# A change to a kernel

A Trainium2 kernel in raw Bass. Each change is traced through the code before it is run; then its result is given, and at the end why.

## The inputs

From the reference program:

~~~python
D_MODEL = 1024
BATCH = 1
SEQ = 1024
DEPTH = 1
NORM_EPS = 1e-6
RWKV_HEAD = 64
RWKV_HEADS = 8
RWKV_DIM = RWKV_HEADS * RWKV_HEAD
DECAY_LORA = 64
ICLR_LORA = 64
GATE_LORA = 160
GN_EPS = 64e-5
MLA_HEADS = 8
Q_LORA = 256
KV_LORA = 128
NOPE_DIM = 64
ROPE_DIM = 32
V_DIM = 64
ROPE_THETA = 10000.0
Q_BLOCK = 128
D_FF = 4 * D_MODEL
RWKV_SIZES = (RWKV_DIM, RWKV_DIM, RWKV_DIM, DECAY_LORA, ICLR_LORA, GATE_LORA)
RWKV_COLS = 3 * RWKV_DIM + DECAY_LORA + ICLR_LORA + GATE_LORA
IN_SIZES = (RWKV_COLS, Q_LORA, KV_LORA, ROPE_DIM, D_MODEL, D_MODEL)
IN_COLS = RWKV_COLS + Q_LORA + KV_LORA + ROPE_DIM + 2 * D_MODEL
kernel_name = 'hybrid_rwkv7_mla_gated_block'
_drawn_inputs = setup_inputs
def setup_inputs(seed: int = 0) -> dict:
    key = jax.random.key(seed)
    ks = jax.random.split(key, 32)
    f32 = jnp.float32
    L = DEPTH
    def nrm(k, shape, scale):
        return jax.random.normal(k, shape, f32) * scale
    def gain(k, shape):
        return 1.0 + 0.05 * jax.random.normal(k, shape, f32)
    return {
        'x': jax.random.normal(ks[0], (BATCH, SEQ, D_MODEL), f32),
        'positions': jnp.broadcast_to(jnp.arange(SEQ, dtype=jnp.int32)[None, :], (BATCH, SEQ)),
        'norm_mix': gain(ks[1], (L, D_MODEL)),
        'w_in': nrm(ks[2], (L, D_MODEL, IN_COLS), D_MODEL ** -0.5),
        'mu_shift': jax.random.uniform(ks[3], (L, RWKV_COLS), f32, 0.0, 1.0),
        'w0': jax.random.uniform(ks[4], (L, RWKV_DIM), f32, -6.0, 1.0),
        'w_up': nrm(ks[5], (L, DECAY_LORA, RWKV_DIM), 0.5 * DECAY_LORA ** -0.5),
        'a0': nrm(ks[6], (L, RWKV_DIM), 0.5),
        'a_up': nrm(ks[7], (L, ICLR_LORA, RWKV_DIM), 0.5 * ICLR_LORA ** -0.5),
        'g_up': nrm(ks[8], (L, GATE_LORA, RWKV_DIM), GATE_LORA ** -0.5),
        'k_k': 0.85 + 0.05 * jax.random.normal(ks[9], (L, RWKV_DIM), f32),
        'k_a': gain(ks[10], (L, RWKV_DIM)),
        'r_k': nrm(ks[11], (L, RWKV_HEADS, RWKV_HEAD), 0.1),
        'ln_w': gain(ks[12], (L, RWKV_DIM)),
        'ln_b': nrm(ks[13], (L, RWKV_DIM), 0.02),
        'w_o_rwkv': nrm(ks[14], (L, RWKV_DIM, D_MODEL), RWKV_DIM ** -0.5),
        'q_norm': gain(ks[15], (L, Q_LORA)),
        'w_uq': nrm(ks[16], (L, Q_LORA, MLA_HEADS * (NOPE_DIM + ROPE_DIM)), Q_LORA ** -0.5),
        'kv_norm': gain(ks[17], (L, KV_LORA)),
        'w_ukv': nrm(ks[18], (L, KV_LORA, MLA_HEADS * (NOPE_DIM + V_DIM)), KV_LORA ** -0.5),
        'w_o_mla': nrm(ks[19], (L, MLA_HEADS * V_DIM, D_MODEL), (MLA_HEADS * V_DIM) ** -0.5),
        'w_out': nrm(ks[20], (L, D_MODEL, D_MODEL), D_MODEL ** -0.5),
        'norm_ffn': gain(ks[21], (L, D_MODEL)),
        'w_ff_up': nrm(ks[22], (L, D_MODEL, D_FF), D_MODEL ** -0.5),
        'w_ff_down': nrm(ks[23], (L, D_FF, D_MODEL), D_FF ** -0.5),
        'norm_final': gain(ks[24], (D_MODEL,)),
    }
def setup_inputs(seed=0):
    import zlib
    import numpy as np
    out = dict(_drawn_inputs(seed))
    spreads = {}
    factors = {'w_up': 7.22,
     'k_k': 29.616,
     'k_a': 3.076,
     'ln_w': 17.054,
     'ln_b': 40.959,
     'q_norm': 8.0,
     'kv_norm': 8.0,
     'norm_ffn': 3.563,
     'r_k': 3.512}
    for name, (base, spread) in spreads.items():
        noise = np.random.default_rng([zlib.crc32(name.encode()), seed]).standard_normal(out[name].shape)
        drawn = base * np.exp(spread * noise) if base else spread * noise
        out[name] = jnp.asarray(drawn.astype(out[name].dtype))
    for name, factor in factors.items():
        out[name] = (out[name] * factor).astype(out[name].dtype)
    return out
~~~

## The kernel

This version passes the check below. Parts that the changes do not touch are left out, as marked.

~~~python
import numpy as np
import concourse.bass as bass
from concourse import mybir
from contextlib import ExitStack
F32, F32R, I32 = mybir.dt.float32, mybir.dt.float32r, mybir.dt.int32
ALU = mybir.AluOpType
ACT = mybir.ActivationFunctionType
AXX = mybir.AxisListType.X
P = 128
T, D, FF = 1024, 1024, 4096
NT, KD, NF = T // P, D // P, FF // P
HALF = 512
NH = 8
# ... lines 14 to 17 left out
RWKV_COLS = 3 * RD + 64 + 64 + LORA_G
NRC = -(-RWKV_COLS // P)
QL, KVL, ROPE, NOPE, VD = 256, 128, 32, 64, 64
CC = QL + KVL + ROPE
QH = NOPE + ROPE
GATE0 = RWKV_COLS + CC
# ... lines 24 to 29 left out
DECAY = float(np.exp(-0.5))
NORM_EPS, GN_EPS = 1e-6, 64e-5
SM_SCALE = float(QH) ** -0.5
# ... lines 33 to 42 left out
WINDOWS = [("z", 12), ("z", 0), ("z", 4), ("z", 8), ("z", 13), ("z", 1), ("z", 5), ("z", 9), ("g", 2),
# ... lines 44 to 50 left out
def shifted(w):
    return sum(kind == "z" for kind, _ in WINDOWS[:w + 1])
def stored_gates(w):
    return sum(kind == "g" for kind, _ in WINDOWS[w % 2:w + 1:2])
TAIL = WINDOWS.index(("z", NRC - 1))
# ... lines 56 to 58 left out
def stored_late(w):
    return sum(2 * TAIL_STORES if m == NRC - 1 else 2 for kind, m in WINDOWS[:w] if kind == "z" and m > 3 * RC)
# ... lines 61 to 73 stand in the diff
TWO_PI = (6.28125, 0.0019350051879882812, 3.01991598e-07)
def halves(u):
    return 1 if u // NH < 4 else 2
groups = halves
# ... lines 78 to 84 left out
        self.sem, self.base, self.n = sem, 0, 0
# ... lines 86 to 95 left out
class Again:
    def __init__(self, sem, start):
        self.sem, self.start = sem, start
    def __call__(self, n):
        return self.sem, self.start + n
# ... lines 101 to 127 left out
NS = NG // 2
# ... lines 129 to 137 left out
def program(nc, a, out):
    ctx = ExitStack()
    top = {}
    def place(at_kb, *tensors):
        with ExitStack() as here:
            if at_kb:
                here.enter_context(nc.sbuf_tensor(f"gap{len(top)}", [P, int(at_kb * KB)], F32))
            got = [here.enter_context(nc.sbuf_tensor(n, s, t)) for n, s, t in tensors]
        used = at_kb + sum(int(np.prod(s[1:])) for _, s, _ in tensors) / KB
        top[tensors[0][0]] = used
        assert used <= 207, (tensors[0][0], used)
        return got
    def sem(name):
        return ctx.enter_context(nc.semaphore(name))
    with ctx:
# ... lines 153 to 166 left out
        uq_raw, ukv_raw = place(187, ("uq_raw", [P, 2, NH * QH], F32), ("ukv_raw", [P, NH * P], F32))
# ... lines 168 to 171 left out
        uq_hi, uq_lo, ukv_hi, ukv_lo = place(
            75, ("uq_hi", [P, 2, T], F32R), ("uq_lo", [P, 2, T], F32R),
            ("ukv_hi", [P, 2, NH * NOPE], F32R), ("ukv_lo", [P, 2, NH * NOPE], F32R))
        ew_raw, ew_hi, ew_lo, ez, cosn, sinn = place(
            99, ("ew_raw", [P, KD, P], F32), ("ew_hi", [P, KD, P], F32R), ("ew_lo", [P, KD, P], F32R), ("ez", [P, T], F32),
# ... lines 177 to 183 stand in the diff
        fw_raw, fw_hi = place(179, ("fw_raw", [P, KD, P], F32), ("fw_hi", [P, KD, P], F32R))
        fz, fw_lo = place(179, ("fz", [P, T], F32)) + place(203, ("fw_lo", [P, KD, P], F32R))
# ... lines 186 to 252 left out
        for w, at in (("A11", 179), ("A22", 183), ("A12", 59), ("S3", 63), ("S2", 67), ("S1", 187), ("S4", 191)):
# ... lines 254 to 270 left out
        xlast = [x[:, 0:4, t1] for x in hT]
        wsm, = place(119, ("wsm", [P, HALF], F32))
# ... lines 273 to 278 stand in the diff
        l21_dram = nc.dram_tensor("l21_spill", [RC, 2, BL, NT * 2 * BL], F32)
        x_dram = nc.dram_tensor("x_spill", [NT * NH, 2, 2, BL, BL], F32)
        z_dram = nc.dram_tensor("z_spill", [NT * NH, 2, BL, BL], F32)
        v_dram = nc.dram_tensor("v_spill", [RC, P, T], F32)
        g_dram = nc.dram_tensor("g_spill", [P, 2, T], F32)
        gt_dram = nc.dram_tensor("g_tail_spill", [2, TW, T], F32)
        r_dram = nc.dram_tensor("r_spill", [NT, NH, P], F32)
        o_dram = nc.dram_tensor("o_spill", [P, 4, T], F32)
        gate_dram = nc.dram_tensor("gate_spill", [2 * KD, P, T], F32)
        ps = [ctx.enter_context(nc.psum_tensor(f"bank{i}", [P, 512], F32)) for i in range(8)]
        s_x = [sem(f"tile_or_slot_loaded{i}") for i in range(NT)]
        s_vec = sem("vectors_loaded")
        s_const = sem("constants_made")
# ... lines 292 to 299 left out
        s_wc = sem("wc_and_early_gate_weights_loaded")
# ... lines 301 to 303 left out
        s_ce = sem("c_and_early_gates_evacuated")
        s_pos = sem("positions_loaded")
        s_posf = sem("positions_float")
        s_tb = sem("rope_tables_made")
        s_sin = sem("angles_and_sines")
        s_css = sem("c_squares")
        s_crt = sem("c_roots")
        s_cn = sem("c_normed")
        s_ct = sem("tables_and_c_transposed")
        s_cth = sem("cT_hi_done")
        s_ctl = sem("cT_lo_done")
        s_u = sem("up_weights_loaded")
        s_uh = sem("up_hi_done")
        s_ul = sem("up_lo_done")
        s_kr = sem("k_rope_rotated_then_evacuated")
        s_qp = sem("qkv_projected")
# ... lines 320 to 326 stand in the diff
        s_ex = sem("exp_done")
        s_pt = sem("probs_transposed")
# ... lines 329 to 337 left out
        s_cst2 = sem("masks_made")
# ... lines 339 to 425 left out
        s_xc = sem("f_sums")
        s_acc = sem("down_added")
# ... lines 428 to 433 stand in the diff
        s_tp = Again(s_rsum, 2)
        s_ua = [Again(s_x[6 + b], 16) for b in range(2)]
        s_ub = [Again(s_w[b], 224) for b in range(2)]
        s_ws = Again(s_ex, 96)
        s_uph, s_upl = Again(s_uh, 3 + KD), Again(s_ul, 3 + KD)
        s_kept = {1: Again(s_gs[0], 112), 2: Again(s_gs[1], 96), 3: Again(s_spv, 64), 4: Again(s_spg, 16 * G_STORES), 5: Again(s_ls, 192),
                6: Again(s_xst, 32), 7: Again(s_zz, 128)}
        s_ld = [Again(s_x[b], 160) for b in range(2)]
        s_hx01 = (Again(s_or, 16), Again(s_ln, 32))
# ... lines 443 to 447 left out
        dch, ach, pch = Chain(sem("dve_chain")), Chain(sem("act_chain")), Chain(sem("pool_chain"))
        x_d = a["x"][0].rearrange("(i p) d -> i p d", p=P)
        win = a["w_in"][0].rearrange("(k p) n -> p k n", p=P)
# ... lines 451 to 454 left out
        def uq_parts(dst, src):
# ... lines 456 to 458 left out
            half = ROPE // 2
# ... lines 460 to 473 left out
        with nc.Block() as block:
            @block.sync
            def _(sp):
                sp.dma_start(posi[0:NT, :], a["positions"][0].rearrange("(i p) -> i p", p=P)).then_inc(s_pos, 16)
                for i in range(4):
                    sp.dma_start(xt[:, i, :], x_d[i]).then_inc(s_x[i], 16)
                sp.dma_start(wc_raw[:], win[:, :, RWKV_COLS:RWKV_COLS + CC]).then_inc(s_wc, 16)
# ... lines 481 to 487 left out
                sp.dma_start(uq_raw[:], a["w_uq"][0].rearrange("(k p) n -> p k n", p=P)).then_inc(s_u, 16)
                sp.dma_start(ukv_raw[:], a["w_ukv"][0]).then_inc(s_u, 16)
                sp.dma_start(wau[0:64, :], a["w_up"][0]).then_inc(s_wau, 16)
                sp.dma_start(wau[64:128, :], a["a_up"][0]).then_inc(s_wau, 16)
                def load_w(w):
                    kind, n = WINDOWS[w]
                    col = n * P + (GATE0 if kind == "g" else 0)
                    sp.dma_start(w_raw[:, w % 2], win[:, :, col:col + P]).then_inc(s_w[w % 2], 16)
                def store_chunk(w):
                    kind, n = WINDOWS[w]
                    if kind == "g":
                        sp.wait_ge(s_ze, 2 * w + 2)
                        sp.dma_start(gate_dram[n], zbuf[:, w % 2, 1:T + 1]).then_inc(s_gs[w % 2], 16)
# ... lines 501 to 509 left out
                    elif 2 * RC <= n < 3 * RC:
# ... lines 511 to 514 left out
                        sp.dma_start(vT[:, i0:i1, c, :], v_dram[c].rearrange("p (i t) -> p i t", t=P)[:, i0:i1, :]).then_inc(s_v, 16)
                sp.wait_ge(s_wc, 16)
                sp.wait_ge(s_tr, 2 * KD)
# ... lines 518 to 539 stand in the diff
                for w in range(NW + 1):
                    if w + 2 < NW:
                        if w == TAIL:
# ... lines 543 to 553 left out
                    if w == 1:
                        sp.wait_ge(s_ce, NT + 6)
                        sp.dma_start(gate_dram[KD], fz[:]).then_inc(s_eg, 16)
# ... lines 557 to 605 left out
                def load_gates(n, b):
                    for w in range(2):
                        sp.dma_start(sgate[b][:, w, :], gate_dram[bass.ds(n + w * KD, 1)].rearrange("o p t -> p (o t)")).then_inc(s_x[2 + b], 16)
# ... lines 609 to 665 left out
                def store_sum(i, g):
                    sp.wait_ge(*(s_xc, 5 * g + (6, 1, 2, 5, 7).index(i) + 1))
# ... lines 668 to 744 left out
            def _(pool):
                pch(pool, nc.gpsimd.memset(small[:, 250:251], NORM_EPS))
                pch(pool, nc.gpsimd.memset(ident[:], 0.0))
                nc.gpsimd.affine_select(out=ident[:], in_=ident[:], compare_op=ALU.not_equal, fill=1.0, base=0,
                                        pattern=[[-1, P]], channel_multiplier=1).then_inc(s_const, 1)
                for j in range(ROPE // 2):
                    ins = nc.gpsimd.memset(invf[:, j:j + 1], float(INV_FREQ[j]))
                ins.then_inc(s_const, 1)
                pch(pool, nc.gpsimd.memset(cneg[:], 0.0))
                nc.gpsimd.affine_select(out=cneg[:], in_=cneg[:], compare_op=ALU.is_ge, fill=NEG, base=0,
                                        pattern=[[-1, P]], channel_multiplier=1).then_inc(s_cst2, 1)
# ... lines 756 to 762 left out
                pool.wait_ge(s_sin, 4)
                pool.wait_ge(s_wcl, KD)
                nc.gpsimd.tensor_scalar(cosn[:], cosv[:].unsqueeze(2).to_broadcast([P, NT, NH, 16]), 1.0, 0.0, ALU.mult, ALU.add)
                for w, sign in enumerate((-1.0, 1.0)):
                    ins = nc.gpsimd.tensor_scalar(sinn[:, :, :, w, :], sinv[:].unsqueeze(2).to_broadcast([P, NT, NH // 2, 16]),
                                                  sign, 0.0, ALU.mult, ALU.add)
                ins.then_inc(s_tb, 1)
                pool.wait_ge(s_ce, NT)
                flat = [rope_t[:, j, :, :] for j in range(4)]
                rotate(cnat[:, :, QL + KVL:QL + KVL + 16], cnat[:, :, QL + KVL + 16:CC], kr[:, :, 0:16], kr[:, :, 16:32],
                       cosv[:], sinv[:], flat).then_inc(s_kr, 1)
                pool.wait_ge(s_kr, 1)
                for k in range(4):
# ... lines 776 to 789 stand in the diff
                pool.wait_ge(s_pre, 4 * RC)
                pch(pool, nc.gpsimd.memset(cmask[:, 1, :], 1.0))
# ... lines 792 to 795 left out
                for r in (0, CH):
                    for w, kind in enumerate((1, 0, 1)):
                        ins = nc.gpsimd.tensor_scalar(cm3[r:r + CH, w * CH:(w + 1) * CH], cmask[r:r + CH, 1, kind * P + r:kind * P + r + CH],
# ... lines 799 to 875 left out
            def _(act):
                act.wait_ge(s_const, 1)
# ... lines 878 to 887 left out
                def uT_high(n):
# ... lines 889 to 891 left out
                    nc.scalar.activation(uT[0][:, k, g * HALF:(g + 1) * HALF], ps[n % 4][:], ACT.Copy,
                                         scale=vcol[:, c:c + 1]).then_inc(s_hi, 1)
# ... lines 894 to 908 left out
                act.wait_ge(s_wc, 16)
# ... lines 910 to 920 left out
                def take_c(i):
                    act.wait_ge(s_cp, i + 1)
                    nc.scalar.activation(cnat[:, i, :], ps[4 + i % 2][:, 0:CC], ACT.Copy).then_inc(s_ce, 1)
                    act.wait_ge(s_ce, i + 1)
                    if i:
                        act.wait_ge(s_css, 2 * i)
                    nc.scalar.activation(cjunk[:, 0:QL], cnat[:, i, 0:QL], ACT.Square,
                                         accum_out=small[:, 32 + i:33 + i]).then_inc(s_css, 1)
                    nc.scalar.activation(cjunk[:, QL:QL + KVL], cnat[:, i, QL:QL + KVL], ACT.Square,
                                         accum_out=small[:, 40 + i:41 + i]).then_inc(s_css, 1)
                def root_c(g):
                    act.wait_ge(s_crt, 2 * g + 1)
                    nc.scalar.activation(of_half(small[:, 64:80], g), of_half(small[:, 48:64], g), ACT.Sqrt).then_inc(s_crt, 1)
# ... lines 934 to 937 left out
                def cT_high(g):
                    for c in range(3):
                        act.wait_ge(s_ct, TABLES + 5 * g + c + 1)
                        v = (VAT["q_norm"] + c) if c < 2 else VAT["kv_norm"]
                        nc.scalar.activation(cT[0][:, c, g * HALF:(g + 1) * HALF], ps[c_bank(g, c)][:], ACT.Copy,
                                             scale=vcol[:, v:v + 1]).then_inc(s_cth, 1)
                take_c(0)
                act.wait_ge(s_sin, 1)
                nc.scalar.activation(sinv[:], ang[:], ACT.Sin).then_inc(s_sin, 1)
                nc.scalar.activation(cosv[:], ang[:], ACT.Sin, scale=0.5).then_inc(s_sin, 1)
# ... lines 948 to 954 left out
                act.wait_ge(s_u, 32)
                round_uq(0)
                round_uq(1)
                nc.scalar.activation(ukv_hi[:].rearrange("p w (h c) -> p h w c", c=NOPE),
                                     ukv_raw[:].rearrange("p (h w c) -> p h w c", w=2, c=NOPE), ACT.Copy).then_inc(s_uh, 1)
                take_c(4)
                act.wait_ge(s_wc, 32)
# ... lines 962 to 968 left out
                for g in range(2):
                    act.wait_ge(s_cp, NT + g + 1)
# ... lines 971 to 984 stand in the diff
                def round_fill(n):
                    act.wait_ge(s_wc, 16 * (3 + n))
                    act.wait_ge(s_cp, NT + 2 + 2 * n)
                    nc.scalar.activation(fw_hi[:], fw_raw[:], ACT.Copy).then_inc(s_wch, 1)
                def evac_fill(n, g, bank, func):
                    act.wait_ge(s_cp, NT + 3 + 2 * n + g)
                    act.wait_ge(s_wcl, KD + 2 + n)
# ... lines 992 to 998 stand in the diff
                        round_fill(1)
                    i, h = u // NH, u % NH
                    n = (i + 1) * P
                    act.wait_ge(s_mx, u + 1)
                    if u >= 2:
                        act.wait_ge(s_pt, pt_of(u - 2) + groups(u - 2))
# ... lines 1005 to 1014 stand in the diff
                evac_second(act, NT * NH - 1)
                def round_w(w):
# ... lines 1017 to 1021 left out
                def evac_chunk(w):
                    kind, slot = WINDOWS[w][0], w % 2
# ... lines 1024 to 1034 left out
                    for g in range(2):
# ... lines 1036 to 1043 left out
                        nc.scalar.activation(zbuf[:, slot, 1 + g * HALF:1 + (g + 1) * HALF], ps[2 * slot + g][:],
                                             ACT.Copy if kind == "z" else ACT.Sigmoid).then_inc(s_ze, 1)
# ... lines 1046 to 1056 left out
                def sigmoids(c):
                    col = lambda name: vcol[:, VAT[name] + c:VAT[name] + c + 1]
                    for g in range(2):
                        act.wait_ge(s_pre, 4 * c + (g + 1))
                        nc.scalar.activation(cum[:, g * HALF:(g + 1) * HALF], ps[4 + g][:], ACT.Sigmoid,
                                             bias=col("w0")).then_inc(s_sg, 1)
                    if c:
                        act.wait_ge(s_rk, c)
                    for g in range(2):
                        act.wait_ge(s_pre, 4 * c + (g + 3))
                        nc.scalar.activation(iclr[:, g * HALF:(g + 1) * HALF], ps[6 + g][:], ACT.Sigmoid,
                                             bias=col("a0")).then_inc(s_sg, 1)
                def square_k(c):
                    act.wait_ge(s_sh, shifted(r_window(c) + 1))
                    nc.scalar.activation(rn[:], zk[:, c, :], ACT.Square,
                                         scale=vcol[:, VAT["k_k"] + c:VAT["k_k"] + c + 1]).then_inc(s_sq, 1)
                def decays(c):
# ... lines 1074 to 1078 left out
                    nc.scalar.activation(edec[:, :, 1:CH + 1], cum[:].rearrange("p (n t) -> p n t", t=CH), ACT.Exp,
                                         scale=-DECAY).then_inc(s_e, 1)
                    nc.scalar.activation(einv[:], cum[:], ACT.Exp, scale=DECAY).then_inc(s_e, 1)
                    nc.scalar.activation(lam[:, c, :], cum[:].rearrange("p (n t) -> p t n", t=CH)[:, CH - 1, :],
                                         ACT.Exp, scale=-DECAY).then_inc(s_e, 1)
# ... lines 1084 to 1293 left out
                def root_h(i):
# ... lines 1295 to 1298 left out
                    nc.scalar.activation(small[:, 16 + i:17 + i], small[:, i:i + 1], ACT.Sqrt,
                                         bias=small[:, 109:110] if last else small[:, 250:251], scale=1.0 / D).then_inc(s_rt, 1)
# ... lines 1301 to 1394 left out
                def final_root(n, i):
                    act.wait_ge(s_ss, 2 * NT + n + 2)
                    bias = small[:, 250:251] if i < NT - 1 else small[:, 104:105]
                    if i == NT - 1:
                        act.wait_ge(s_fir, 2)
                    nc.scalar.activation(small[:, 72 + n:73 + n], small[:, 32 + n:33 + n], ACT.Sqrt, bias=bias, scale=1.0 / D).then_inc(s_rt, 1)
# ... lines 1401 to 1463 left out
            def _(dve):
                dve_ms = nc.vector.memset(vrow[:], 0.0)
                dve_ms.then_inc(s_vec, 1)
                dve.wait_ge(s_pos, 16)
                nc.vector.tensor_copy(posr[0:NT, :], posi[0:NT, :]).then_inc(s_posf, 1)
                dve.wait_ge(s_vt, 1)
                dve.wait_ge(s_const, 2)
# ... lines 1471 to 1478 left out
                nc.vector.tensor_scalar(ang[:], ang[:], 3.1415925, -3.1415925, ALU.min, ALU.max).then_inc(s_sin, 1)
# ... lines 1480 to 1539 left out
                dve.wait_ge(s_sin, 3)
                dch(dve, nc.vector.tensor_tensor(cosv[:], cosv[:], cosv[:], ALU.mult))
                nc.vector.tensor_scalar(cosv[:], cosv[:], -2.0, 1.0, ALU.mult, ALU.add).then_inc(s_sin, 1)
# ... lines 1543 to 1555 left out
                for n in range(TABLES):
                    dve.wait_ge(s_ct, n + 1)
                    nc.vector.tensor_copy((cosT, sinT)[n // 2][:, (n % 2) * HALF:(n % 2 + 1) * HALF], ps[n][:]).then_inc(s_qd, 1)
                def norm_c(g):
                    dve.wait_ge(s_css, 2 * 4 * (g + 1))
                    t0 = 4 * g
                    dch(dve, nc.vector.tensor_scalar(small[:, 48 + t0:52 + t0], small[:, 32 + t0:36 + t0], 1.0 / QL, NORM_EPS, ALU.mult, ALU.add))
                    nc.vector.tensor_scalar(small[:, 56 + t0:60 + t0], small[:, 40 + t0:44 + t0], 1.0 / KVL, NORM_EPS, ALU.mult,
                                            ALU.add).then_inc(s_crt, 1)
                    dve.wait_ge(s_crt, 2 * g + 2)
                    inv_root(of_half(small[:, 80:96], g), of_half(small[:, 64:80], g), of_half(small[:, 48:64], g),
                             of_half(small[:, 216:232], g))
                    for i in range(t0, t0 + 4):
                        nc.vector.tensor_scalar(cnat[:, i, 0:QL], cnat[:, i, 0:QL], small[:, 80 + i:81 + i], None, ALU.mult)
                        nc.vector.tensor_scalar(cnat[:, i, QL:QL + KVL], cnat[:, i, QL:QL + KVL], small[:, 88 + i:89 + i], None,
                                                ALU.mult).then_inc(s_cn, 1)
# ... lines 1572 to 1575 left out
                        dve.wait_ge(s_cth, 3 * g + c + 1)
                        nc.vector.scalar_tensor_tensor(cT[1][:, c, sl], ps[c_bank(g, c)][:], vcol[:, v:v + 1],
                                                       cT[0][:, c, sl].bitcast(F32), ALU.mult, ALU.subtract).then_inc(s_ctl, 1)
# ... lines 1579 to 1601 stand in the diff
                    if u == 0:
                        dve.wait_ge(s_cst2, 1)
                    if u >= 2:
                        dve.wait_ge(s_ex, ex_of(u - 2) + halves(u - 2))
# ... lines 1606 to 1620 stand in the diff
                    dve.wait_ge(s_pt, pt_of(u) + 1)
                    if u >= 4:
# ... lines 1623 to 1637 left out
                def rest_fill(n):
                    dve.wait_ge(s_wch, KD + 2 + n)
                    nc.vector.tensor_tensor(fw_lo[:], fw_raw[:], fw_hi[:].bitcast(F32), ALU.subtract).then_inc(s_wcl, 1)
# ... lines 1641 to 1761 left out
                for w in range(NW + 1):
                    if w == r_window(0) + 4:
                        dve.wait_ge(s_spo, 16)
                        dve.wait_ge(s_eg, 48)
# ... lines 1766 to 2027 left out
                def weight_sum(w, g):
                    ua, ub = up_a[g % 2], up_b[g % 2]
                    at = ("S1", "S2", "S3", "S4").index(w)
# ... lines 2031 to 2241 left out
            def _(pe):
                pe.wait_ge(s_const, 1)
                pe.wait_ge(s_posf, 1)
# ... lines 2245 to 2257 left out
                def project_c(i, k0=0, k1=KD):
                    if i >= 2 and k0 == 0:
                        pe.wait_ge(s_ce, i - 1)
# ... lines 2261 to 2270 left out
                def tables():
                    pe.wait_ge(s_tb, 1)
                    for n in range(TABLES):
# ... lines 2274 to 2276 left out
                        ins.then_inc(s_ct, 1)
                def transpose_c(g):
                    pe.wait_ge(s_cn, 4 * (g + 1))
                    for c in range(3):
                        if g == 0:
                            pe.wait_ge(s_qd, c + 1)
                        elif c:
                            pe.wait_ge(s_ctl, c)
                        else:
                            pe.wait_ge(s_qd, TABLES)
# ... lines 2287 to 2289 left out
                        ins.then_inc(s_ct, 1)
# ... lines 2291 to 2297 left out
                def transpose_kr():
                    pe.wait_ge(s_kr, 1)
                    pe.wait_ge(s_ce, NT)
                    for g in range(2):
                        for j in range(4):
                            ins = nc.tensor.transpose(ps[4 + g][0:ROPE, j * P:(j + 1) * P], kr[:, 4 * g + j, :], ident[:])
                        ins.then_inc(s_ct, 1)
                def project(n):
                    kind, g, j = OUTS[n]
                    bank = ps[BANKS[n % 8]]
                    if n >= 8:
                        pe.wait_ge(s_qa, evacuated_act(n - 8))
                        pe.wait_ge(s_qd, evacuated_dve(n - 8))
                    elif n in (1, 2):
# ... lines 2312 to 2317 stand in the diff
                        terms = [(st[:, 2, tok], mv[:, 1, :]) for st, mv in ((cT[0], ukv_hi), (cT[1], ukv_hi), (cT[0], ukv_lo))]
                    elif kind == "k":
# ... lines 2320 to 2322 left out
                    else:
                        pe.wait_ge(s_ul, 2)
                        col = {"x": 2 * j * P, "rot": (2 * j + 1) * P, "q": (4 + j) * P}[kind]
# ... lines 2326 to 2329 left out
                    ins.then_inc(s_qp, 1)
# ... lines 2331 to 2356 left out
                for n in range(len(OUTS)):
                    project(n)
                def scores(u):
                    i, h = u // NH, u % NH
# ... lines 2361 to 2370 stand in the diff
                    for g in range(groups(u)):
                        pe.wait_ge(s_ex, ex_of(u) + g + 1)
# ... lines 2373 to 2376 left out
                        for b in range(4 * g, min(i + 1, 4 * g + 4)):
                            ins = nc.tensor.transpose(ps[4 if g == 0 else 7][:, (b % 4) * P:(b % 4 + 1) * P],
                                                      pexp[:, u % 2, b * P:(b + 1) * P], ident[:])
# ... lines 2380 to 2394 left out
                def fill(bank, g, j0, j1):
                    for j in range(j0, j1):
                        k = j // 3
                        st, mv = ((fw_hi, uT[0]), (fw_lo, uT[0]), (fw_hi, uT[1]))[j % 3]
                        ins = nc.tensor.matmul(ps[bank][:], st[:, k, :], mv[:, k, g * HALF:(g + 1) * HALF],
                                               start=(j == 0), stop=(j == 3 * KD - 1))
                    if j1 == 3 * KD:
# ... lines 2402 to 2408 stand in the diff
                        scores(u + 1)
                    if u >= 3 and u % 2 == 1:
# ... lines 2411 to 2417 left out
                    if u == 4 * NH - 2:
                        pe.wait_ge(s_ce, NT + 4)
# ... lines 2420 to 2440 left out
                def half_chunk(w, g):
# ... lines 2442 to 2450 left out
                    elif w == 1:
                        pe.wait_ge(s_ce, NT + 4 + g + 1)
# ... lines 2453 to 2534 left out
                tiles = ((0, 0), (1, 1), (0, 1), (1, 0))
# ... lines 2536 to 2583 left out
                def solve_a(i):
# ... lines 2585 to 2588 left out
                    for c in range(RC):
                        for m, h in tiles:
                            rows = slice(CH * m, CH * m + CH)
                            bank, o = ((4, 0), (6, 256))[m]
# ... lines 2593 to 2870 left out
                for q in range(len(DOWN) - 1):
# ... lines 2872 to 2877 left out
                    at = [down_splits(NS * q + g - 1) + 2 for g in range(NS)]
# ... lines 2879 to 2912 left out
~~~

## The check

Each version is built for the chip and then run in the instruction-level simulator with its race detector on. The run must end, and the outputs must be finite and agree with the reference within bounds. A version can fail by a data race, a semaphore race, a deadlock, NaN or inf, wrong values, a read of memory that it has not written, or a refusal by the build. The simulator fills memory that was never written with NaN and refuses most reads of bytes that still belong to an earlier tile. The race detector takes semaphore waits and drains, with what follows from them, as order. Queue order serves between TensorE's matmuls and transposes, except in the row-tile case below; on another engine it does not order a compute instruction's write after an earlier compute instruction's read, whatever the distance. It also counts as data races, when nothing orders them, two engines on one PSUM bank and 32-partition quadrant, reads included; two matmuls from different row tiles of one tiling mode into one bank and quadrant; and two Pool instructions in which different Q7 cores both read or both write the same 16 partitions, the cores being counted from each operand's start partition. A wait on an engine's compute instruction covers its earlier compute instructions. Most reads of SBUF or PSUM bytes last written under another tensor's name are refused, padding included.

## Change 1, to the kernel above

~~~diff
--- before.py
+++ after.py
@@ -61,13 +61,13 @@
 G_STORES = stored_late(NW)
 TABLES = 4
 OUTS = [o for g in range(2) for o in
-        [(kind, g, j) for j in range(2) for kind in ("x", "rot")] + [(kind, g, j) for kind in ("q", "k") for j in range(NH // 2)]]
+        [(kind, g, j) for j in range(2) for kind in ("x", "rot")] + [(kind, g, j) for j in range(NH // 2) for kind in ("q", "k")]]
 OUTS += [("v", i // 4, i) for i in range(NT)]
 BANKS = (2, 6, 7, 4, 5, 3, 0, 1)
 def evacuated_act(n):
     return sum(kind in "qk" or kind == "v" and j % 2 == 0 for kind, _, j in OUTS[:n + 1])
 def evacuated_dve(n):
-    return TABLES + sum(kind != "v" or j % 2 == 1 for kind, _, j in OUTS[:n + 1])
+    return TABLES + sum(kind != "q" and (kind != "v" or j % 2 == 1) for kind, _, j in OUTS[:n + 1])
 FILL_UNITS = 16
 INV_FREQ = (1.0 / (np.float32(10000.0) ** (np.arange(ROPE // 2, dtype=np.float32) * np.float32(2.0 / ROPE)))).astype(np.float32)
 ROUND_MAGIC = 1.5 * 2.0 ** 23
@@ -177,7 +177,13 @@
             ("cosn", [P, NT, NH, 16], F32), ("sinn", [P, NT, NH // 2, 2, 16], F32))
         rp_cos, rp_sin, qr = place(187, ("rp_cos", [P, HALF], F32), ("rp_sin", [P, HALF], F32), ("qr", [P, 2, HALF], F32))
         cosT, sinT = place(197, ("cosT", [P, T], F32), ("sinT", [P, T], F32))
-        qT, kT = place(99, ("qT", [P, NH, T], F32), ("kT", [P, NH, T], F32))
+        kn, kr3 = place(99, ("kn", [P, NH, T], F32R), ("kr3", [P, T], F32R))
+        qh0, ql0, qr30, qh1, ql1, qr31, qr_in = place(
+            135, ("qh0", [P, 2, 4, P], F32R), ("ql0", [P, 2, 4, P], F32R), ("qr30", [P, NH, P], F32R),
+            ("qh1", [P, 2, 4, P], F32R), ("ql1", [P, 2, 4, P], F32R), ("qr31", [P, NH, P], F32R), ("qr_in", [P, NH, P], F32))
+        qh, ql, qr3 = (qh0, qh1), (ql0, ql1), (qr30, qr31)
+        qn = place(139, ("qn0", [P, 2, 4, P], F32)) + place(151, ("qn1", [P, 2, 4, P], F32))
+        qs = place(195, ("qs0", [P, HALF], F32)) + place(205, ("qs1", [P, HALF], F32))
         vm, pexp = place(75, ("vm", [P, NT, NH * VD], F32), ("pexp", [P, 2, T], F32))
         pT, = place(163, ("pT", [P, 4, NT, P], F32))
         oT, = place(187, ("oT", [P, 4, T], F32))
@@ -273,6 +279,8 @@
         z_raw = [place(at, (f"z_raw{n}", [P, 2, HALF], F32))[0] for n, at in enumerate((107, 111, 119, 123))]
         hjunk2, = place(115, ("hjunk2", [P, D], F32))
         nfin, = place(3, ("nfin", [P, D], F32))
+        q_dram = nc.dram_tensor("q_spill", [NT, P, 4, P], F32)
+        qr_dram = nc.dram_tensor("q_rope_spill", [NT, NH, ROPE, P], F32)
         h_dram = nc.dram_tensor("h_spill", [NT, P, D], F32)
         f_dram = nc.dram_tensor("f_spill", [7, NG, P, HALF], F32)
         l_dram = nc.dram_tensor("l_spill", [RC, NT * 2, P, BL], F32)
@@ -320,7 +328,7 @@
         s_qa = sem("qkv_evacuated_act")
         s_qd = sem("tables_and_qkv_evacuated_dve")
         s_rs = sem("q_rope_summed")
-        s_rd = sem("rope_rows_spread")
+        s_rd = sem("q_rope_stored")
         s_eg = sem("early_gates_stored")
         s_sc = sem("scores_done")
         s_mx = sem("negated_max_done")
@@ -428,6 +436,12 @@
         s_fin = sem("rows_finished")
         s_fir = sem("final_inverse_roots")
         s_out = sem("out_stored")
+        s_qst = (Again(s_pos, 16), Again(s_u, 32))
+        s_qt = (Again(s_css, 16), Again(s_sin, 4))
+        s_qrt = Again(s_posf, 1)
+        s_qh, s_ql = Again(s_crt, 4), Again(s_tb, 1)
+        s_rh, s_rl = Again(s_cn, 8), Again(s_cst2, 1)
+        s_krl = Again(s_const, 2)
         s_hst = Again(s_spo, 16)
         s_raw = Again(s_mx, 64)
         s_ts = Again(s_sc, 64)
@@ -518,22 +532,47 @@
                 sp.dma_start(ew_raw[:], win[:, :, GATE0:GATE0 + P]).then_inc(s_wc, 16)
                 sp.wait_ge(s_ce, NT + 2)
                 sp.dma_start(gate_dram[0], ez[:]).then_inc(s_eg, 16)
-                sp.wait_ge(s_kr, 3)
-                sp.wait_ge(s_ct, TABLES + 8)
-                sp.dma_start(kT[NOPE:QH, 1:NH, :], kT[NOPE:QH, 0:1, :].to_broadcast([ROPE, NH - 1, T])).then_inc(s_rd, 16)
+                def store_q(g):
+                    tiles = slice(4 * g, 4 * g + 4)
+                    for j in range(NH // 2):
+                        if j < 2:
+                            sp.wait_ge(s_rs, 2 * g + j + 1)
+                            sp.dma_start(qr_dram[tiles, 4 * j:4 * j + 4].rearrange("i n r q -> (n r) i q"),
+                                         qr[:, j, :].rearrange("p (i q) -> p i q", q=P)).then_inc(s_rd, 16)
+                        sp.wait_ge(s_qa, evacuated_act(OUTS.index(("q", g, j))))
+                        sp.dma_start(q_dram[tiles, :, j, :].rearrange("i p q -> p i q"),
+                                     qs[j % 2][:].rearrange("p (i q) -> p i q", q=P)).then_inc(s_qst[j % 2].sem, 16)
+                    sp.wait_ge(s_rd, 32 * (g + 1))
+                    for b in range(2):
+                        sp.wait_ge(*s_qst[b](32 * (g + 1)))
+                def load_q(i):
+                    if i >= 2:
+                        sp.wait_ge(s_sc, NH * (i - 1))
+                    for half in range(2):
+                        sp.dma_start(qn[i % 2][64 * half:64 * half + 64].rearrange("d h j q -> d h (j q)"),
+                                     q_dram[i].rearrange("(h d) j q -> d h (j q)", h=2)).then_inc(s_qt[i % 2].sem, 16)
+                def load_q_rope(i):
+                    if i >= 1:
+                        sp.wait_ge(*s_rl(i))
+                    for r in range(3):
+                        sp.dma_start(qr_in[ROPE * r:ROPE * r + ROPE, :, :], qr_dram[i].rearrange("n r q -> r n q")).then_inc(s_qrt.sem, 16)
                 sp.wait_ge(s_eg, 16)
-                for k in range(4):
-                    g, j = k // 2, k % 2
-                    sp.wait_ge(s_rs, k + 1)
-                    for h in range(4):
-                        sp.dma_start(qT[NOPE:QH, 4 * j + h, g * HALF:(g + 1) * HALF],
-                                     qr[ROPE * h:ROPE * (h + 1), j, :]).then_inc(s_rd, 16)
+                store_q(0)
+                load_q(0)
+                load_q_rope(0)
+                load_q(1)
+                store_q(1)
                 sp.wait_ge(s_qp, OUTS.index(("q", 1, NH // 2 - 1)) + 1)
                 sp.dma_start(fw_raw[:], win[:, :, GATE0 + P:GATE0 + 2 * P]).then_inc(s_wc, 16)
-                sp.wait_ge(s_ce, NT + 4)
-                sp.dma_start(gate_dram[1], fz[:]).then_inc(s_eg, 16)
-                sp.wait_ge(s_eg, 32)
-                sp.dma_start(fw_raw[:], win[:, :, GATE0 + KD * P:GATE0 + (KD + 1) * P]).then_inc(s_wc, 16)
+                load_q_rope(1)
+                for i in range(2, NT):
+                    load_q_rope(i)
+                    load_q(i)
+                    if i == 3:
+                        sp.wait_ge(s_ce, NT + 4)
+                        sp.dma_start(gate_dram[1], fz[:]).then_inc(s_eg, 16)
+                        sp.wait_ge(s_eg, 32)
+                        sp.dma_start(fw_raw[:], win[:, :, GATE0 + KD * P:GATE0 + (KD + 1) * P]).then_inc(s_wc, 16)
                 sp.wait_ge(s_pv, NT * NH // 2)
                 load_w(0)
                 load_w(1)
@@ -776,14 +815,26 @@
                     g, j = k // 2, k % 2
                     pool.wait_ge(s_qd, evacuated_dve(OUTS.index(("rot", g, j))))
                     if k == 2:
-                        pool.wait_ge(s_rd, 16 * (1 + 2 * 4))
+                        pool.wait_ge(s_rd, 32)
                     nc.gpsimd.tensor_tensor(qr[:, j, :], rp_cos[:], rp_sin[:], ALU.add).then_inc(s_rs, 1)
+                def q_low(i):
+                    b = i % 2
+                    pool.wait_ge(*s_qh(i + 1))
+                    nc.gpsimd.tensor_tensor(ql[b][:], qn[b][:], qh[b][:].bitcast(F32), ALU.subtract).then_inc(s_ql.sem, 1)
+                    pool.wait_ge(*s_ql(i + 1))
+                    pool.wait_ge(*s_rh(i + 1))
+                    r = slice(2 * ROPE, 3 * ROPE)
+                    nc.gpsimd.tensor_tensor(qr3[b][r], qr_in[r], qr3[b][r].bitcast(F32), ALU.subtract).then_inc(s_rl.sem, 1)
+                    pool.wait_ge(*s_rl(i + 1))
+                q_low(0)
                 nc.gpsimd.memset(bones[:], 0.0).then_inc(s_bo, 1)
                 pool.wait_ge(s_bo, 1)
                 nc.gpsimd.memset(bones[0:64, 0:64], 1.0).then_inc(s_bo, 1)
                 pool.wait_ge(s_bo, 2)
                 nc.gpsimd.memset(bones[64:128, 64:128], 1.0).then_inc(s_bo, 1)
                 pool.wait_ge(s_bo, 3)
+                for i in range(1, NT):
+                    q_low(i)
                 pool.wait_ge(s_pv, NT * NH // 2)
                 nc.gpsimd.memset(zbuf[:, :, 0:1], 0.0).then_inc(s_z0, 1)
                 nc.gpsimd.memset(edec[:, :, 0:1], 1.0).then_inc(s_z0, 1)
@@ -971,14 +1022,35 @@
                     nc.scalar.activation(ez[:, g * HALF:(g + 1) * HALF], ps[6 + g][:], ACT.Sigmoid).then_inc(s_ce, 1)
                 for g in range(2):
                     act.wait_ge(s_ct, TABLES + 3 + g + 1)
-                    nc.scalar.activation(kT[NOPE:QH, 0, g * HALF:(g + 1) * HALF], ps[4 + g][0:ROPE, :], ACT.Copy).then_inc(s_kr, 1)
+                    nc.scalar.activation(kr3[0:ROPE, g * HALF:(g + 1) * HALF], ps[4 + g][0:ROPE, :], ACT.Copy).then_inc(s_kr, 1)
                 cT_high(1)
+                act.wait_ge(s_kr, 3)
+                nc.scalar.activation(kr3[2 * ROPE:3 * ROPE, :], kr3[0:ROPE, :].bitcast(F32), ACT.Copy).then_inc(s_kr, 1)
                 act.wait_ge(s_eg, 16)
+                def q_high(i):
+                    b = i % 2
+                    act.wait_ge(*s_qt[b](32 * (i // 2 + 1)))
+                    nc.scalar.activation(qh[b][:], qn[b][:], ACT.Copy).then_inc(s_qh.sem, 1)
+                def q_rope_high(i):
+                    act.wait_ge(*s_qrt(48 * (i + 1)))
+                    nc.scalar.activation(qr3[i % 2][0:3 * ROPE], qr_in[0:3 * ROPE], ACT.Copy).then_inc(s_rh.sem, 1)
                 for n, (kind, g, j) in enumerate(OUTS):
-                    if kind in "qk":
+                    if kind == "q":
                         act.wait_ge(s_qp, n + 1)
-                        nc.scalar.activation((qT if kind == "q" else kT)[0:NOPE, 2 * j, g * HALF:(g + 1) * HALF],
-                                             ps[BANKS[n % 8]][0:NOPE, :], ACT.Copy).then_inc(s_qa, 1)
+                        if 4 * g + j >= 2:
+                            act.wait_ge(*s_qst[j % 2](16 * ((4 * g + j) // 2)))
+                        nc.scalar.activation(qs[j % 2][:], ps[BANKS[n % 8]][:], ACT.Copy, scale=SM_SCALE).then_inc(s_qa, 1)
+                    elif kind == "k":
+                        act.wait_ge(s_qp, n + 1)
+                        for h in range(2):
+                            ins = nc.scalar.activation(kn[64 * g:64 * g + 64, 2 * j + h, g * HALF:(g + 1) * HALF],
+                                                       ps[BANKS[n % 8]][64 * h:64 * h + 64, :], ACT.Copy)
+                        ins.then_inc(s_qa, 1)
+                        if (g, j) == (1, 1):
+                            q_high(0)
+                            q_rope_high(0)
+                        if (g, j) == (1, 3):
+                            q_high(1)
                     elif kind == "v" and j % 2 == 0:
                         act.wait_ge(s_qp, n + 1)
                         nc.scalar.activation(vm[:, j, :], ps[BANKS[n % 8]][:], ACT.Copy).then_inc(s_qa, 1)
@@ -992,7 +1064,13 @@
                     nc.scalar.activation(fz[:, g * HALF:(g + 1) * HALF], ps[bank][:], func).then_inc(s_ce, 1)
                 act.wait_ge(s_qp, len(OUTS))
                 round_fill(0)
+                q_rope_high(1)
                 for u in range(NT * NH):
+                    if u >= NH and u // NH + 1 < NT:
+                        if u % NH == 3:
+                            q_high(u // NH + 1)
+                        if u % NH == 4:
+                            q_rope_high(u // NH + 1)
                     if u in (FILL_UNITS // 2 + 1, FILL_UNITS + 1):
                         evac_fill(0, u // FILL_UNITS, 1 + 2 * (u // FILL_UNITS), ACT.Copy)
                     if u == 3 * NH:
@@ -1005,10 +1083,10 @@
                     sc = small[:, 192 + u % 2:193 + u % 2]
                     b0 = 2 * (u % 2)
                     n0 = min(n, 512)
-                    nc.scalar.activation(pexp[:, u % 2, 0:n0], ps[b0][:, 0:n0], ACT.Exp, bias=sc, scale=SM_SCALE,
+                    nc.scalar.activation(pexp[:, u % 2, 0:n0], ps[b0][:, 0:n0], ACT.Exp, bias=sc,
                                          accum_out=psums[:, 0, u:u + 1]).then_inc(s_ex, 1)
                     if n > 512:
-                        nc.scalar.activation(pexp[:, u % 2, 512:n], ps[b0 + 1][:, 0:n - 512], ACT.Exp, bias=sc, scale=SM_SCALE,
+                        nc.scalar.activation(pexp[:, u % 2, 512:n], ps[b0 + 1][:, 0:n - 512], ACT.Exp, bias=sc,
                                              accum_out=psums[:, 1, u:u + 1]).then_inc(s_ex, 1)
                     if u >= 1 and groups(u - 1) == 2:
                         evac_second(act, u - 1)
@@ -1579,23 +1657,32 @@
                 norm_c(0)
                 cT_low(0)
                 norm_c(1)
+                for g in range(2):
+                    sl = slice(g * HALF, (g + 1) * HALF)
+                    dve.wait_ge(s_kr, 2 + g)
+                    nc.vector.tensor_tensor(kr3[ROPE:2 * ROPE, sl], ps[4 + g][0:ROPE, :], kr3[0:ROPE, sl].bitcast(F32),
+                                            ALU.subtract).then_inc(s_krl.sem, 1)
                 cT_low(1)
                 dve.wait_ge(s_eg, 16)
                 for n, (kind, g, j) in enumerate(OUTS):
                     sl, bank = slice(g * HALF, (g + 1) * HALF), ps[BANKS[n % 8]]
-                    if kind == "v" and j % 2 == 0:
+                    if kind == "q" or kind == "v" and j % 2 == 0:
                         continue
                     dve.wait_ge(s_qp, n + 1)
                     if kind == "x":
                         if 2 * g + j:
                             dve.wait_ge(s_rs, 2 * g + j)
-                        nc.vector.tensor_tensor(rp_cos[:], bank[:], cosT[:, sl], ALU.mult).then_inc(s_qd, 1)
+                        nc.vector.scalar_tensor_tensor(rp_cos[:], bank[:], SM_SCALE, cosT[:, sl], ALU.mult, ALU.mult).then_inc(s_qd, 1)
                     elif kind == "rot":
-                        nc.vector.tensor_tensor(rp_sin[:], bank[:], sinT[:, sl], ALU.mult).then_inc(s_qd, 1)
+                        nc.vector.scalar_tensor_tensor(rp_sin[:], bank[:], SM_SCALE, sinT[:, sl], ALU.mult, ALU.mult).then_inc(s_qd, 1)
                     elif kind == "v":
                         nc.vector.tensor_copy(vm[:, j, :], bank[:]).then_inc(s_qd, 1)
                     else:
-                        nc.vector.tensor_copy((qT if kind == "q" else kT)[0:NOPE, 2 * j + 1, sl], bank[NOPE:P, :]).then_inc(s_qd, 1)
+                        dve.wait_ge(s_qa, evacuated_act(n))
+                        for h in range(2):
+                            ins = nc.vector.tensor_tensor(kn[64 * (1 - g):64 * (1 - g) + 64, 2 * j + h, sl], bank[64 * h:64 * h + 64, :],
+                                                          kn[64 * g:64 * g + 64, 2 * j + h, sl].bitcast(F32), ALU.subtract)
+                        ins.then_inc(s_qd, 1)
                 def row_max(u):
                     i = u // NH
                     dve.wait_ge(s_sc, u + 1)
@@ -1606,15 +1693,13 @@
                     b0, n = 2 * (u % 2), (i + 1) * P
                     db = ps[b0 + i // 4][:, (i % 4) * P:(i % 4 + 1) * P]
                     dch(dve, nc.vector.tensor_tensor(db, db, cneg[:], ALU.add))
-                    m = 160 + 4 * (u % 2)
+                    m, sc = 160 + 4 * (u % 2), small[:, 192 + u % 2:193 + u % 2]
                     if n <= 512:
-                        dch(dve, nc.vector.tensor_reduce(small[:, m:m + 1], ps[b0][:, 0:n], AXX, ALU.max, negate=True))
+                        nc.vector.tensor_reduce(sc, ps[b0][:, 0:n], AXX, ALU.max, negate=True).then_inc(s_mx, 1)
                     else:
                         dch(dve, nc.vector.tensor_reduce(small[:, m + 1:m + 2], ps[b0][:], AXX, ALU.max, negate=True))
                         dch(dve, nc.vector.tensor_reduce(small[:, m + 2:m + 3], ps[b0 + 1][:, 0:n - 512], AXX, ALU.max, negate=True))
-                        dch(dve, nc.vector.tensor_tensor(small[:, m:m + 1], small[:, m + 1:m + 2], small[:, m + 2:m + 3], ALU.min))
-                    nc.vector.tensor_scalar(small[:, 192 + u % 2:193 + u % 2], small[:, m:m + 1], SM_SCALE, None,
-                                            ALU.mult).then_inc(s_mx, 1)
+                        nc.vector.tensor_tensor(sc, small[:, m + 1:m + 2], small[:, m + 2:m + 3], ALU.min).then_inc(s_mx, 1)
                 def pt_first(u):
                     i = u // NH
                     n = min(i + 1, 4)
@@ -2312,6 +2397,7 @@
                         pe.wait_ge(s_ce, NT + n)
                     elif n in (3, 4):
                         pe.wait_ge(s_kr, n - 1)
+                        pe.wait_ge(*s_krl(n - 2))
                     pe.wait_ge(s_ctl, 3 if g == 0 and n < 5 else 4 if n == 5 else 5 if n == 6 else 6)
                     if kind == "v":
                         tok = slice(j * P, (j + 1) * P)
@@ -2361,10 +2447,18 @@
                     n, b0 = (i + 1) * P, 2 * (u % 2)
                     if u >= 2:
                         pe.wait_ge(s_ex, ex_of(u - 2) + halves(u - 2))
-                    for g in range(halves(u)):
-                        w = min(n - 512 * g, 512)
-                        ins = nc.tensor.matmul(ps[b0 + g][:, 0:w], qT[0:QH, h, i * P:(i + 1) * P],
-                                               kT[0:QH, h, 512 * g:512 * g + w], start=True, stop=True)
+                    b, at = i % 2, (h % 2, h // 2)
+                    if h == 0:
+                        pe.wait_ge(*s_ql(i + 1))
+                        pe.wait_ge(*s_rl(i + 1))
+                    parts = [(ps[b0 + g][:, 0:min(n - 512 * g, 512)], slice(512 * g, min(n, 512 * g + 512)), g) for g in range(halves(u))]
+                    for o, keys, g in parts:
+                        nc.tensor.matmul(o, qh[b][:, at[0], at[1], :], kn[:, h, keys], start=True, stop=False)
+                    for o, keys, g in parts:
+                        nc.tensor.matmul(o, qr3[b][0:3 * ROPE, h, :], kr3[0:3 * ROPE, keys], start=False, stop=False)
+                    for o, keys, g in reversed(parts):
+                        r = slice(64 * g, 64 * g + 64)
+                        ins = nc.tensor.matmul(o, ql[b][r, at[0], at[1], :], kn[r, h, keys], start=False, stop=True)
                     ins.then_inc(s_sc, 1)
                 def transpose_probs(u):
                     i = u // NH
@@ -2402,7 +2496,7 @@
                         ins.then_inc(s_cp, 1)
                 pe.wait_ge(s_qa, evacuated_act(len(OUTS) - 1))
                 pe.wait_ge(s_qd, evacuated_dve(len(OUTS) - 1))
-                pe.wait_ge(s_rd, 16 * (1 + 16))
+                pe.wait_ge(s_kr, 4)
                 scores(0)
                 for u in range(NT * NH):
                     if u + 1 < NT * NH:
~~~

### Trace

1. Hunks in order.
- `OUTS`: q and k interleaved per j; `evacuated_dve` drops "q".
- Placement: `kn` 99–131, `kr3` 131–135, `qh0` 135, `ql0`/`qn0` 139, `qr30` 143, `qh1` 147, `ql1`/`qn1` 151, `qr31` 155, `qr_in` 159–163, `qs0` 195–197, `qs1` 205–207.
- DRAM `q_dram`, `qr_dram`; `s_rd` renamed.
- New `Again` aliases on `s_pos`, `s_u`, `s_css`, `s_sin`, `s_posf`, `s_crt`, `s_tb`, `s_cn`, `s_cst2`, `s_const`.
- SP: `store_q`, `load_q`, `load_q_rope`; the second fill weight load moved into `i == 3`.
- Pool: `s_rd` wait of 32; `q_low`.
- ACT: `kr3`, `qs`, `kn`, `q_high`, `q_rope_high`; Exp unscaled.
- DVE: `kr3` low, scaled rope products, `kn` low, direct max.
- PE: `s_krl` wait, three-part scores, `s_kr` 4.

2. Indices. g=0: x0 rot0 x1 rot1 at n=0..3, q0 k0 … k3 at 4..11; g=1 at 12..23; v at 24..31. Banks for n=3,4 are 4,5, which hold the k-rope transposes. PE waits for `s_kr` n−1 and `s_krl(n-2)`, so the ACT and DVE reads precede the overwrite. DVE reads `ps[4+g]` after `s_kr` 2+g, so it does not collide with ACT. A k bank is read by DVE only after `dve.wait_ge(s_qa, evacuated_act(n))`.

3. Space. `qs1` ends at 207 KiB = 211968 bytes, equal to the assert limit, which is allowed. `qr` spans 191–195 and `cosT`/`sinT` span 197–205, so `qs0` and `qs1` sit in the gaps. `qs0` overlaps `ukv_raw` (193–197). ACT rounded it earlier. The DVE low part precedes `norm_c`, and the projection depends on `s_ctl`, which comes later on DVE.

4. Alias bases. `s_pos` 16 (one DMA), `s_u` 32, `s_css` 16 (8×2), `s_sin` 4, `s_posf` 1, `s_crt` 4, `s_tb` 1, `s_cn` 8, `s_cst2` 1, `s_const` 2. All match the printed increments.

5. Do the `qs` store counts admit two meanings? ACT writes q(0,2) after `s_qst[0](16)`, and the second store on that semaphore waits for that write. Each slot therefore has one store in flight. q(1,0) waits for 32 and q(1,3) for 48. `s_rd`: SP waits for 32 after two stores, before `store_q(1)` issues more. Those later stores also wait for `s_rs` 3, which follows Pool's own wait of 32.

6. `s_qt[b]`: two DMAs per load, waits at 32·(i//2+1). `load_q(2)` waits for `s_sc` ≥ 8, which follows `s_ql(1)`, `s_qh(1)` and the wait of 32. `s_qrt`: three DMAs, waits at 48(i+1). The next load waits for `s_rl(i)`, which follows `s_rh(i)`. Every wait names a full count.

7. Does SP deadlock against ACT before attention? `load_q(0)`, `load_q_rope(0)` and `load_q(1)` need only `store_q(0)`. In `store_q(1)`, j=0 needs `s_rs` 3 and q(1,0); j=1 needs q(1,1) at n=18. ACT's `q_high(0)` after n=19 needs the loads issued earlier. At n=20 ACT waits for `s_qst[0](48)`, the store of q(1,0), already issued. Pool reaches `q_low(0)` after the four rope sums. `load_q_rope(1)` waits for `s_rl(1)`, met by `q_low(0)`. No cycle forms.

8. Deadlock in the unit loop? `q_high(i+1)` at u=8i+3 needs `load_q(i+1)`, which needs `s_sc` ≥ 8i, already met. `q_rope_high(i+1)` needs `s_rl(i+1)` from `q_low(i)`, done before scores(8i). For i=3, SP waits for `s_ce` NT+4. That comes from `evac_fill` at u=17, before `q_high(3)` at u=19. `load_q_rope(3)` and `load_q(3)` issue ahead of that wait. The second fill weight goes out near u=17–19, and `round_fill(1)` needs it around u=24. `load_q_rope(4)` follows and is needed at u=28. The order holds.

9. Aliased `qn`/`ql`. The DMA writes `qn`, ACT reads it into `qh`, then Pool reads `qn` and writes `ql` in place. PE reads those bytes under `ql`, which was the last writer's name. The next load into the slot waits for `s_sc` ≥ 8(i−1), covering all of tile i−2's scores. All 128 partitions of `qn` are written by the two half loads.

10. Is the first `load_q(0)` at 139–143 ordered after earlier tenants? It follows `store_q(0)`, so k/q projections up to n=10 have run. The placement lines for `cT`, `cnat` and `kr` are left out. The old `kT` covered 131–163 and was written from the first k-rope evacuation on, and from n=8 for heads, so that range was free at this stage. `kr3` at 131 is written at the same point as old `kT` head 0.

11. Overwrite of `qr3[b]` and `qh[b]`. `q_high(i+1)` waits on `s_qt`, which follows `s_sc` ≥ 8i, so PE's reads of tile i−1 are done. `q_rope_high` follows it on ACT, after that same wait. The `qr_in` overwrite waits for `s_rl(i)`, covering the Pool read and, through `s_rh`, the ACT read. `q_rope_high(1)` writes a fresh `qr31`.

12. Do different row tiles write one bank? For one part (i<4), matmul 2 uses rows 0:96 and matmul 3 rows 0:64 on the same bank; both start at row 0. For two parts, the third group writes g=1 from rows 64:128 into bank b0+1, then g=0 from rows 0:64 into bank b0. These are different row tiles but different banks. The 96-row matmul on b0+1 that precedes it is of another tiling mode. The next 64-row pair, unit u+1, uses the other two banks. Unit u+2 is behind `s_ex`, with bank b0 always on rows 0:64 and b0+1 on rows 64:128. Each bank keeps one row tile.

13. Values. `qn[64*half+d, h, j]` duplicates head 2j+h on both halves, and `at = (h%2, h//2)` selects it. `kn` holds hi on rows 64g and lo on the other rows, so matmul 1 gives qh·(hi+lo). Matmul 3 uses rows 64g, the hi part for keys of half g. `kr3` is hi, lo, hi. `qr3` is hi, hi, lo, with Pool subtracting in place on 64:96. `SM_SCALE` is applied to q nope in ACT and to q rope in DVE, and removed from the Exp and the max. `qr_dram[tiles, 4j:4j+4]` maps partition (n r) to head 4j+n, as before.

14. Legality. DVE `kn` low has one PSUM input and one SBUF input, in different partitions where `h` and `g` differ. The Trainium skill (VectorE: DVE Perf Modes) refuses only differing start partitions among SBUF inputs, and there is one here. Pool operands share start partitions 0 or 64 and are all in SBUF. Each Pool op is followed by its own wait. No DMA targets F32R. ACT's `kr3[64:96]` copy waits for `s_kr` 3, and PE waits for 4. The DVE low rows are covered by `s_krl(2)` at n=4.

15. `row_max` now writes `sc` directly after `s_ex` of u−2, the wait that already guarded it, and `dch` orders the mask add before the reduce. `s_cst2` ≥ 1 at u=0 shares a semaphore with `s_rl`. Its later increments follow the first on the Pool queue, with Pool waits in between.

16. Weighing. No printed line shows a fault: counts, slots and the split arithmetic agree. The riskiest new access is the pair of 64-row matmuls in `scores`, closed by `r = slice(64 * g, 64 * g + 64)` writing bank `b0 + g`. Next is the `qn`/`ql` alias, closed by `sp.wait_ge(s_sc, NH * (i - 1))`. The forecast is a pass, with residual risk from unprinted placements.

Verdict before the run: it passes the check (chance of passing: 62 in 100).

### Result

The version passed the check. It also gave the right result on a Trainium2 chip.

## Why change 1 passed

A near version failed with a data race:

~~~text
RaceCondition: Serialization hazard (Pool instruction with Q7 core 4 reading SBUF partitions 64-79 then Pool instruction with Q7 core 0 reading SBUF partitions 64-79): the earlier instruction is Pool instruction #40 and engine Pool is only synchronized with Pool instructions through #38 when the current instruction issues; two Q7 cores both reading, or both writing, the same 16 SBUF partitions at the same time can corrupt data and hang the Pool engine (seen on trn2 hardware). Make the Pool engine wait for the earlier instruction's completion before it issues the current one.
Earlier instruction:
[cut]
~~~

From that version to this one:

~~~diff
--- before.py
+++ after.py
@@ -822,7 +822,9 @@
                     pool.wait_ge(*s_qh(i + 1))
                     nc.gpsimd.tensor_tensor(ql[b][:], qn[b][:], qh[b][:].bitcast(F32), ALU.subtract).then_inc(s_ql.sem, 1)
+                    pool.wait_ge(*s_ql(i + 1))
                     pool.wait_ge(*s_rh(i + 1))
                     r = slice(2 * ROPE, 3 * ROPE)
                     nc.gpsimd.tensor_tensor(qr3[b][r], qr_in[r], qr3[b][r].bitcast(F32), ALU.subtract).then_inc(s_rl.sem, 1)
+                    pool.wait_ge(*s_rl(i + 1))
                 q_low(0)
                 nc.gpsimd.memset(bones[:], 0.0).then_inc(s_bo, 1)
~~~

The weakest place is the two Pool subtractions in `q_low`. The first, `tensor_tensor(ql[b][:], qn[b][:], ...)`, starts at partition 0, so Q7 core 4 reads partitions 64-79. The second works on `r = slice(2 * ROPE, 3 * ROPE)`, rows 64 to 95. Cores are counted from the operand's start partition, so core 0 reads 64-79.

The rule comes from the check and the message: two Pool instructions whose different cores both read or both write the same 16 partitions need a completion wait or an explicit drain between them, even on different tensors. The Trainium skill, GPSIMD Engine Reference, states that consecutive Pool instructions are no barrier between the cores.

The near version lacked that wait. Only `pool.wait_ge(*s_rh(i + 1))` stood between the two, and it waits on ScalarE's `q_rope_high`, which does not depend on the `ql` subtraction. The message shows core 4 in #40, then core 0, with Pool synchronized only through #38. The instruction text is cut, but that order, a start-0 read and then a start-64 read, is the order of this pair, and the first added wait stands between the two.

`pool.wait_ge(*s_ql(i + 1))` closes it. `pool.wait_ge(*s_rl(i + 1))` covers the reverse order, the rows-64 subtraction before the next start-0 instruction (the `bones` memset or the next `q_low`). No version missing only that wait is shown. This version also gave the right result on a Trainium2 chip.

The trace in hindsight. Step 14 decided it: Pool operands start at 0 or 64, and "Each Pool op is followed by its own wait", true of both `q_low` instructions. Read as a claim about every Pool op it is false: no printed Pool wait on `s_rs` follows the four `qr` sums. It never named the core hazard, and step 16 ranked the 64-row matmuls riskiest instead.

Step 14's "No DMA targets F32R" holds for the added DMAs: the loads target `qn` and `qr_in`, the stores `q_dram` and `qr_dram`, all F32.

Steps 3 (the DVE low part of `ukv`), 4 (semaphore totals) and 10 (placements of `cT`, `cnat`, `kr`) rested on left-out lines. The pass settles those doubts, and step 12's row-tile question, for the check.

To carry over. When a change puts two Pool compute instructions with different start partitions next to each other, check whether their partition ranges overlap, even on different tensors. If they do, look for a Pool wait that covers the first one's completion (on it or on a later Pool compute instruction), or an explicit drain, in both orders around a loop.
